# A change to a kernel

A Trainium2 kernel in Tile. Each change is traced through the code before it is run; then its result is given, and at the end why.

## The inputs

From the reference program:

~~~python
D_MODEL = 1024
BATCH = 1
SEQ = 256
DEPTH = 2
N_MIXERS = 2
N_ATTN_LAYERS = (DEPTH + 1) // 2
N_SSD_LAYERS = DEPTH // 2
MEM_LEN = 256
EPS = 1e-6
DA_HEAD_DIM = 64
DA_N_HEADS = D_MODEL // (2 * DA_HEAD_DIM)
DA_QK_WIDTH = DA_N_HEADS * 2 * DA_HEAD_DIM
DA_V_WIDTH = DA_N_HEADS * 2 * DA_HEAD_DIM
DA_IN_WIDTH = 2 * DA_QK_WIDTH + DA_V_WIDTH
Q_BLOCK = 128
ROPE_THETA = 10000.0
SSD_EXPAND = 2
SSD_D_INNER = SSD_EXPAND * D_MODEL
SSD_HEAD_DIM = 64
SSD_N_HEADS = SSD_D_INNER // SSD_HEAD_DIM
SSD_N_GROUPS = 8
SSD_HEADS_PER_GROUP = SSD_N_HEADS // SSD_N_GROUPS
SSD_D_STATE = 128
SSD_CONV_WIDTH = 4
SSD_CONV_DIM = SSD_D_INNER + 2 * SSD_N_GROUPS * SSD_D_STATE
SSD_IN_WIDTH = SSD_D_INNER + SSD_CONV_DIM + SSD_N_HEADS
SSD_CHUNK = 128
XA_N_HEADS = 4
XA_HEAD_DIM = D_MODEL // XA_N_HEADS
FFN_HIDDEN = 2816
kernel_name = "hybrid_diffattn_mamba2_macaron_memxattn"
~~~

The reference program's inputs, by name, type and shape:

~~~text
x: float32 [1, 256, 1024]
mem: float32 [1, 256, 1024]
positions: int32 [1, 256]
ffn1_norm: float32 [2, 1024]
ffn1_w_gate: float32 [2, 1024, 2816]
ffn1_w_up: float32 [2, 1024, 2816]
ffn1_w_down: float32 [2, 2816, 1024]
mix_norm: float32 [2, 1024]
da_w_in: float32 [1, 1024, 3072]
da_lambda_q1: float32 [1, 64]
da_lambda_k1: float32 [1, 64]
da_lambda_q2: float32 [1, 64]
da_lambda_k2: float32 [1, 64]
da_subln: float32 [1, 128]
da_w_out: float32 [1, 1024, 1024]
ssd_w_in: float32 [1, 1024, 6176]
ssd_conv_w: float32 [1, 4, 4096]
ssd_conv_b: float32 [1, 4096]
ssd_dt_bias: float32 [1, 32]
ssd_A_log: float32 [1, 32]
ssd_D: float32 [1, 32]
ssd_gnorm: float32 [1, 2048]
ssd_w_out: float32 [1, 2048, 1024]
xa_norm: float32 [2, 1024]
xa_mem_norm: float32 [2, 1024]
xa_w_q: float32 [2, 1024, 1024]
xa_w_kv: float32 [2, 1024, 2048]
xa_w_o: float32 [2, 1024, 1024]
ffn2_norm: float32 [2, 1024]
ffn2_w_gate: float32 [2, 1024, 2816]
ffn2_w_up: float32 [2, 1024, 2816]
ffn2_w_down: float32 [2, 2816, 1024]
final_norm: float32 [1024]
~~~

## The kernel

This version passes the check below. Parts that the changes do not touch are left out, as marked.

~~~python
from contextlib import ExitStack
import concourse.bass as bass
import concourse.tile as tile
from concourse import mybir
from concourse._compat import with_exitstack
F32 = mybir.dt.float32
F32R = mybir.dt.float32r
BF16 = mybir.dt.bfloat16
I32 = mybir.dt.int32
AF = mybir.ActivationFunctionType
ALU = mybir.AluOpType
AX = mybir.AxisListType
# ... lines 13 to 42 left out
def trunk(ctx, tc, a, out):
# ... lines 44 to 69 left out
    load_x(0)
    warm = slot("warm")
    nc.vector.memset(warm, 0.0)
    cst = const.tile([P, C_W - P], F32, name="cst")
    triu = cst[:, C_TRIU - P:C_TRIU]
    neghalf = const.tile([P, 16], F32, name="neghalf")
    nc.gpsimd.memset(neghalf, -0.5)
    class Pipe:
        def __init__(self):
            self.t = 0.0
            self.q = []
        def after(self, us, f):
            self.q.append((self.t + us, f))
        def pe(self, us):
            self.t += us
            while True:
                due = [e for e in self.q if e[0] <= self.t]
                if not due:
                    return
                self.run(min(due, key=lambda e: e[0]))
        def when(self, us, cond, f):
            self.after(us, lambda: f() if cond() else self.when(0.6, cond, f))
        def run(self, e):
            self.q.remove(e)
            e[1]()
        def need(self, lst, i):
            while i >= len(lst) or lst[i] is None:
                e = min(self.q, key=lambda e: e[0])
                self.t = max(self.t, e[0])
                self.run(e)
            return lst[i]
    pipe = Pipe()
    units = []
    written = []
    class W:
        def __init__(self, src, k0, nk, c0, n):
            self.src, self.k0, self.nk, self.c0, self.n = src, k0, nk, c0, n
            self.t = None
        def load(self, k=None, nk=None):
            if k is None:
                if self.t is not None:
                    return
                k, nk = 0, self.nk
            if self.t is None:
                t = wp.tile([P, 2048], F32, name="w", tag="w")
                self.t = t[:, :self.nk * self.n].rearrange("p (k c) -> p k c", c=self.n)
            r0 = (self.k0 + k) * P
            nc.sync.dma_start(self.t[:, k:k + nk, :], self.src[r0:r0 + nk * P, self.c0:self.c0 + self.n]
                              .rearrange("(k p) c -> p k c", p=P))
    class Pair:
        def __init__(self, parts, k0):
            self.parts, self.k0 = parts, k0
            self.t = None
        def load(self):
            if self.t is not None:
                return
            self.t = wp.tile([P, 2048], F32, name="w", tag="w").rearrange("p (k c) -> p k c", c=512)
            o = 0
            for src, c0, n in self.parts:
                nc.sync.dma_start(self.t[:, :, o:o + n], src[self.k0 * P:(self.k0 + 4) * P, c0:c0 + n]
                                  .rearrange("(k p) c -> p k c", p=P))
                o += n
    class Sum:
        def __init__(self, l, r, into=None):
            self.l, self.r, self.into, self.k0 = l, r, into, 0
            self.t = None
        def load(self):
            if self.t is not None:
                return
            self.l.load()
            if self.into is None:
                self.r.load()
                self.t = wp.tile([P, 2048], F32, name="w", tag="w").rearrange("p (k c) -> p k c", c=512)
            else:
                self.t = self.l.t
            w = self.r
            if self.into == "dma":
                for k in (0, 2):
                    r0 = (w.k0 + k) * P
                    nc.gpsimd.dma_start(self.t[:, k:k + 2, :], w.src[r0:r0 + 2 * P, w.c0:w.c0 + w.n]
# ... lines 150 to 156 stand in the diff
            self.hi = None
        def split(self):
            if self.hi is not None:
                return
            hi = hp.tile([P, 1024], F32R, name="whi", tag="hi")
            lo = hp.tile([P, 1024], F32R, name="wlo", tag="lo")
            ncol = sum(n for _, _, n in self.parts)
            self.hi, self.lo = (t[:, :self.nk * ncol].rearrange("p (k c) -> p k c", c=ncol) for t in (hi, lo))
            o = 0
            for w, c0, n in self.parts:
                w.load()
                src = w.t[:, self.k0 - w.k0:self.k0 - w.k0 + self.nk, c0:c0 + n]
                hv = self.hi[:, :, o:o + n]
                nc.scalar.copy(hv, src)
                self.eng.tensor_tensor(self.lo[:, :, o:o + n], src, hv.bitcast(F32), op=ALU.subtract)
                o += n
    grans = []
    done = [0]
    def ready(n):
        while done[0] < min(len(grans), n):
            grans[done[0]].split()
            done[0] += 1
    def use(gr):
        for g in gr:
            ready(g.at + AHEAD + 1)
            yield g
    def run_units():
        for gs, _ in units:
            for g in gs:
                g.at = len(grans)
                grans.append(g)
        E = mybir.EngineType
        with tc.manual_schedule(engines={E.PE, E.DVE, E.Activation, E.SP}):
            begin(first_norm)
            for gs, f in units[:2]:
                f(*gs)
        for gs, f in units[2:written[0]]:
            f(*gs)
        with tc.manual_schedule(engines={E.PE}):
            for gs, f in units[written[0]:written[1]]:
                f(*gs)
        for gs, f in units[written[1]:]:
            f(*gs)
    def mm3(o, lh, ll, rh, rl, start, stop, onto=False):
        nc.tensor.matmul(o, lhsT=lh, rhs=rh, start=start, stop=False, skip_group_check=onto)
        nc.tensor.matmul(o, lhsT=lh, rhs=rl, start=False, stop=False, skip_group_check=onto)
        nc.tensor.matmul(o, lhsT=ll, rhs=rh, start=False, stop=stop, skip_group_check=onto)
    def proj(kind, src, c0, ncol, norm, name, fins, eng=None):
        nk = 2048 // ncol
        ws = [W(src, k, nk, c0, ncol) for k in range(0, KT, nk)]
        for i, fin in enumerate(fins):
            def run(*gr, fin=fin):
                ps = v2(acc(name))
                for g in use(gr):
                    for k in range(g.nk):
                        kt = g.k0 + k
                        xh, xl = pipe.need(norm.x, kt)
                        for j in range(2):
                            js = slice(j * P, (j + 1) * P)
                            flags = (kt == 0 and j == 0, kt == KT - 1 and j == 1)
                            if kind == "a":
                                mm3(ps[:, j, :], g.hi[:, k, js], g.lo[:, k, js], xh, xl, *flags)
                            else:
                                mm3(ps[:, j, :], xh[:, js], xl[:, js], g.hi[:, k, :], g.lo[:, k, :], *flags)
                        pipe.pe(0.72)
                fin(ps)
            units.append(([Gran(k, 4, (ws[k // nk], 256 * i, 256), eng=eng if k and not i else None) for k in (0, 4)], run))
    def columns(src, c0, norm, name, fins):
        ws = [W(src, k, 4, c0, 512) for k in (0, 4)]
        out = []
        for i, fin in enumerate(fins):
            box = []
            for k0 in (0, 4):
                def step(g, fin=fin, box=box):
                    if not box:
                        box.append(v2(acc(name)))
                    for k in range(g.nk):
                        kt = g.k0 + k
                        xh, xl = pipe.need(norm.x, kt)
                        for j in range(2):
                            js = slice(j * P, (j + 1) * P)
                            mm3(box[0][:, j, :], g.hi[:, k, js], g.lo[:, k, js], xh, xl,
                                kt == 0 and j == 0, kt == KT - 1 and j == 1)
                        pipe.pe(0.72)
                    if g.k0:
                        fin(box[0])
                out.append((Gran(k0, 4, (ws[k0 // 4], 256 * i, 256)), step))
        return out
    def wide(parts, norm, name, fin, eng=None, single=False):
        ws = [[W(src, k, 4, c0, n) for k in range(0, KT, 4)] for src, c0, n in parts]
        def run(*gr):
            ps = [acc(name) for _ in range(2)]
            for g in use(gr):
                for k in range(g.nk):
                    kt = g.k0 + k
                    xh, xl = pipe.need(norm.x, kt)
                    if single and kt < 4:
                        for i, (l, r) in enumerate(((xh, g.hi), (xl, g.hi), (xh, g.lo))):
                            for t in range(2):
                                nc.tensor.matmul(ps[t], lhsT=l[:, t * P:(t + 1) * P], rhs=r[:, k, :],
                                                 start=kt == 0 and i == 0, stop=False)
                        pipe.pe(1.36)
                        continue
                    for t in range(2):
                        ts = slice(t * P, (t + 1) * P)
                        mm3(ps[t], xh[:, ts], xl[:, ts], g.hi[:, k, :], g.lo[:, k, :], kt == 0, kt == KT - 1)
                        pipe.pe(0.68)
            fin(ps)
        cut = [(k, 1) for k in range(KT)] if single else ((0, 2), (2, 2), (4, 2), (6, 2))
        units.append(([Gran(k, nk, *((w[k // 4], 0, n) for w, (_, _, n) in zip(ws, parts)),
                            eng=eng if k in ((3, 5) if single else (6,)) else None) for k, nk in cut], run))
    def stream(parts, norm, name, fin):
        ws = [Pair(parts, k) for k in range(0, KT, 4)]
        ps = []
        def step(g):
            if not ps:
                ps.extend(acc(name) for _ in range(2))
            for k in range(g.nk):
                kt = g.k0 + k
                xh, xl = pipe.need(norm.x, kt)
                for t in range(2):
                    ts = slice(t * P, (t + 1) * P)
                    mm3(ps[t], xh[:, ts], xl[:, ts], g.hi[:, k, :], g.lo[:, k, :], kt == 0, kt == KT - 1)
                    pipe.pe(0.68)
            if kt == KT - 1:
# ... lines 282 to 294 stand in the diff
        def s(i):
            return lambda k: tuple(v[:, k * P:(k + 1) * P] for v in pipe.need(mix, i))
        plan = [(x1, s(0)), (b11, a(0, 0)), (b22, s(1)), (x2, s(2)), (b21, a(0, 1)), (x3, s(3)), (x4, a(1, 1))]
        out = []
        for i in order:
            w, lhs = plan[i]
            for k0 in (0, 2):
                def step(g, i=i, lhs=lhs, k0=k0):
                    if not k0:
                        banks[i] = banks[ONTO[i]] if i in ONTO else acc("seven")
                    for k in range(k0, k0 + 2):
                        lh, ll = lhs(k)
                        mm3(banks[i], lh, ll, g.hi[:, k - k0, :], g.lo[:, k - k0, :], k == 0 and i < 2, k == 3, onto=i in ONTO)
                        pipe.pe(0.68)
                    if k0:
                        for w in {0: (x2, x3), 3: (x4,)}.get(i, ()):
                            w.load()
                        after(i, banks)
                out.append((Gran(w.k0 + k0, 2, (w, 0, 512)), step))
        return out
    def share(hosts, s, counts):
        out, hosts = [], list(hosts)
        for i, n in enumerate(counts):
            out += hosts[:n] + s[2 * i:2 * i + 2]
            hosts = hosts[n:]
        return out + hosts
    def weave(steps):
        def run(*gr):
            for g, (_, f) in zip(use(gr), steps):
                f(g)
        units.append(([g for g, _ in steps], run))
    def down(src, half, ks, lhs, banks, first, last):
        def step(g):
            if not banks:
                banks.extend(acc("out") for _ in range(2))
            for k in range(g.nk):
                kt = g.k0 + k
                for t in range(2):
                    xh, xl = pipe.need(lhs, kt)
                    ts = slice(t * P, (t + 1) * P)
                    mm3(banks[t], xh[:, ts], xl[:, ts], g.hi[:, k, :], g.lo[:, k, :], kt == first, kt == end)
                    pipe.pe(0.68)
                if kt == end:
                    last(half, banks)
        end = ks[-1][0] + ks[-1][1] - 1 if last else -1
        return [(Gran(k, 2, (w, 0, 512)), step) for w in [W(src, k0, nk, half * 512, 512) for k0, nk in ks]
                for k in range(w.k0, w.k0 + w.nk, 2)]
    def out_b(src, nkt, lhs, fin, order, hooks={}):
        banks = [[], []]
        first, last = order[0], order[-1] + 3
        def run(*gr, half):
            if not banks[half]:
                banks[half] += [acc("out") for _ in range(2)]
            for g in use(gr):
                for k in range(g.nk):
                    kt = g.k0 + k
                    for t in range(2):
                        xh, xl = pipe.need(lhs, kt)
                        ts = slice(t * P, (t + 1) * P)
                        mm3(banks[half][t], xh[:, ts], xl[:, ts], g.hi[:, k, :], g.lo[:, k, :], kt == first, kt == last)
                        pipe.pe(0.68)
                    if kt == last:
                        fin(half, banks[half])
        for half, k0 in [(c, k) for k in order for c in range(2)]:
            if (half, k0) in hooks:
                units.append(([], hooks[half, k0]))
            w = W(src, k0, 4, half * 512, 512)
            for k in range(k0, k0 + 4, 2):
                units.append(([Gran(k, 2, (w, 0, 512))], lambda *gr, half=half: run(*gr, half=half)))
    def split_act(dst_hi, dst_lo, src, scale):
        if not isinstance(src, (list, tuple)):
            dst_hi, dst_lo, src, scale = [dst_hi], [dst_lo], [src], [scale]
        for h_, s_, c_ in zip(dst_hi, src, scale):
            nc.scalar.activation(h_, s_, AF.Copy, scale=c_)
        for h_, l_, s_, c_ in zip(dst_hi, dst_lo, src, scale):
            nc.vector.scalar_tensor_tensor(l_, s_, c_, h_.bitcast(F32), op0=ALU.mult, op1=ALU.subtract)
    def rpow(src, scale, n, name, eps=EPS):
        m = sm.tile([P, 16], F32, name="msq", tag="msq")
        nc.vector.tensor_scalar(m[:, :n], src, scale, eps, op0=ALU.mult, op1=ALU.add)
        c = sm.tile([P, 16], F32, name=name, tag=name)
        nc.gpsimd.tensor_tensor(c[:, :n], m[:, :n], neghalf[:, :n], op=ALU.pow)
        return c
    def combine(y, out, waits, pre=()):
# ... lines 378 to 380 left out
        def mix(i, l, r, op):
# ... lines 382 to 391 left out
        steps = [*pre, lambda: mix(0, part(1, 0), part(1, 1), ALU.subtract), lambda: cut(0),
                 lambda: mix(2, 0, part(0, 0), ALU.subtract), lambda: mix(1, 2, part(0, 1), ALU.add), lambda: cut(1),
                 lambda: cut(2), lambda: mix(3, part(0, 0), part(1, 0), ALU.subtract), lambda: cut(3)]
        for f, w in zip(steps, waits):
            pipe.after(w, f)
    class Norm:
# ... lines 398 to 407 left out
        def square(self, c):
# ... lines 409 to 412 left out
            if self.n == 2:
                s = sm.tile([P, 16], F32, name="nsum", tag="nsum")
                nc.vector.tensor_tensor(s[:, 0:2], self.ss[:, 0:2], self.ss[:, 2:4], op=ALU.add)
# ... lines 416 to 431 left out
        def put(self, k, *pss):
# ... lines 433 to 435 left out
            if self.mixes:
                if units and self is not first_norm:
# ... lines 438 to 443 left out
        def blocks(self):
# ... lines 445 to 448 left out
            def full(p):
                for j in range(2):
                    xh, xl = self.x[2 * p + j]
                    nc.vector.tensor_tensor(v2(self.y[p])[:, j, :], xh.bitcast(F32), xl.bitcast(F32), op=ALU.add)
# ... lines 453 to 457 left out
        def add(self, c):
# ... lines 459 to 465 left out
    def upd(scale, norm):
        def fin(c, ps):
            for t in range(2):
                if scale == 1.0:
                    nc.vector.tensor_tensor(h[t][c], ps[t], h[t][c], op=ALU.add)
                else:
                    nc.vector.scalar_tensor_tensor(h[t][c], ps[t], scale, h[t][c], op0=ALU.mult, op1=ALU.add)
            norm.add(c)
        return fin
    cols0 = const.tile([P, KT + 1], F32, name="cols0")
    def begin(norm):
# ... lines 477 to 506 left out
        def second():
# ... lines 508 to 512 left out
        pipe.after(2.7, second)
# ... lines 514 to 516 left out
    first_norm = nrm = Norm(cols0, mixes=True)
# ... lines 518 to 560 left out
    def mem_prep():
# ... lines 562 to 566 left out
        nc.vector.tensor_tensor(mss[:, 4:6], mss[:, 0:2], mss[:, 2:4], op=ALU.add)
        nc.vector.tensor_scalar(mcol[:, 2:4], mss[:, 4:6], 1.0 / D, EPS, op0=ALU.mult, op1=ALU.add)
# ... lines 569 to 586 left out
    def lam_col():
# ... lines 588 to 590 left out
        nc.vector.tensor_reduce(lam[:, 0:2], pr, axis=AX.X, op=ALU.add)
# ... lines 592 to 597 left out
    def rope_tables():
# ... lines 599 to 610 left out
        for step in (2.0 ** 19, 2.0 ** 7, 2.0 ** -5):
            big = 1.5 * 2.0 ** 23 * step
            part = work("part", S)
            v.tensor_scalar(part, rest, big, big, op0=ALU.add, op1=ALU.subtract)
# ... lines 615 to 621 left out
            v.tensor_scalar(k, f, 12582912.0, 12582912.0, op0=ALU.add, op1=ALU.subtract)
            v.tensor_tensor(f, f, k, op=ALU.subtract)
            v.scalar_tensor_tensor(f, part, c2, f, op0=ALU.mult, op1=ALU.add)
            if first:
                v.scalar_tensor_tensor(tot, part, c3, f, op0=ALU.mult, op1=ALU.add)
                first = False
            else:
                v.scalar_tensor_tensor(f, part, c3, f, op0=ALU.mult, op1=ALU.add)
                v.tensor_tensor(tot, tot, f, op=ALU.add)
        v.scalar_tensor_tensor(tot, rest, 1.0 / TWO_PI, tot, op0=ALU.mult, op1=ALU.add)
        k = work("whole2", S)
        v.tensor_scalar(k, tot, 12582912.0, 12582912.0, op0=ALU.add, op1=ALU.subtract)
# ... lines 634 to 636 left out
        v.tensor_scalar(neg, neg, -1.0, 0.25, op0=ALU.mult, op1=ALU.add)
# ... lines 638 to 641 left out
    def ffn_hidden(nm, l, norm, fin, tail, extra=None):
# ... lines 643 to 650 left out
        def gate_fin(c):
            def fin(ps):
                if c == 0:
                    pipe.after(T["gate"], gated(c, ps, 512))
                else:
                    gated(c, ps, 512)()
            return fin
        def up_fin(c, o=0, n=512):
            def fin(ps):
                if o:
                    gated(c, ps, n)()
                us = box.pop(c)
                for t in range(2):
                    nc.vector.scalar_tensor_tensor(us[t][:, :n], ps[t][:, o:o + n], norm.col[:, t:t + 1], us[t][:, :n],
                                                   op0=ALU.mult, op1=ALU.mult)
                pipe.after(T["hid"], lambda: turn(c, us, n))
                extras(c)
            return fin
        def extras(c):
            for i in (2 * c, 2 * c + 1):
                if extra and i in extra:
                    extra[i]()
        def seven_fin(c):
            us, t = {}, {}
            def after(i, b):
                v = nc.vector
                def copy():
                    t[i] = work(f"p{i}")
                    nc.scalar.copy(t[i], b[i])
                def c12():
                    us[0] = t[3]
                    v.tensor_tensor(us[0], b[2], t[3], op=ALU.subtract)
                    nc.scalar.copy(b[2], t[1])
                    nc.scalar.activation(us[0], us[0], AF.Silu, scale=norm.col[:, 0:1])
                def c22():
                    us[1] = t[0]
                    v.tensor_tensor(t[0], t[0], b[5], op=ALU.subtract)
                    nc.scalar.activation(t[0], t[0], AF.Silu, scale=norm.col[:, 1:2])
                    if c == 4:
                        extras(6)
                def up(r):
                    v.scalar_tensor_tensor(us[r], b[i], norm.col[:, r:r + 1], us[r], op0=ALU.mult, op1=ALU.mult)
                    if r:
                        pipe.after(T["hid"], lambda: turn(c, [us[0], us[1]], 512))
                        extras(c)
                pipe.after(0.7, {0: copy, 1: copy, 3: copy, 2: c12, 5: c22, 4: lambda: up(0), 6: lambda: up(1)}[i])
            return after
        def turn(c, us, n):
            for i in range(0, n // P, 2):
                tp = v2(small_ps("htp"))
                for j in range(2):
                    for t in range(2):
                        nc.tensor.transpose(tp[:, j, t * P:(t + 1) * P], us[t][:, (i + j) * P:(i + j + 1) * P], ident)
                hi = v2(slot("hid_hi", F32R))
                lo = v2(slot("hid_lo", F32R))
                nc.scalar.copy(hi, tp)
                nc.vector.tensor_tensor(lo, tp, hi.bitcast(F32), op=ALU.subtract)
                for j in range(2):
                    hid[4 * c + i + j] = (hi[:, j, :], lo[:, j, :])
        wg, wu = a[nm + "_w_gate"][l], a[nm + "_w_up"][l]
        wide([(wg, 0, 512)], norm, "gate", gate_fin(0), **({} if units else dict(single=True, eng=nc.gpsimd)))
        c = HID // 512
        half = stream([(wg, c * 512, 256), (wu, c * 512, 256)], norm, "gateup", up_fin(c, 256, 256))
        five, six = [0, 1, 1, 1, 1, 0, 1], [1, 1, 1, 1, 1, 0, 1]
        if norm is first_norm:
            wide([(wu, 0, 512)], norm, "up", up_fin(0))
            n = half + stream([(wg, 512, 512)], norm, "gate", gate_fin(1)) + stream([(wu, 512, 512)], norm, "up", up_fin(1))
            counts = {2: [5, 1, 1, 1, 1, 1, 1], 3: [1, 1, 2, 1, 1, 1, 1], 4: [1, 1, 1, 1, 1, 1, 1]}
        else:
            n = stream([(wu, 0, 512)], norm, "up", up_fin(0)) + half
            counts = {1: six, 2: five, 3: six, 4: five}
        wd = a[nm + "_w_down"][l]
        def part(half, ps):
            def go():
                for t in range(2):
                    nc.vector.scalar_tensor_tensor(h[t][half], ps[t], 0.5, h[t][half], op0=ALU.mult, op1=ALU.add)
            pipe.after(0.7, go)
        d0 = down(wd, 0, [(0, 4), (20, 2), (4, 4), (8, 4), (12, 4), (16, 4)], hid, [], 0, fin)
        d1 = down(wd, 1, [(0, 4), (20, 2), (4, 4), (8, 4)], hid, [], 0, part)
        for i, j in ((0, 2), (2, 3), (3, 5), (5, 7)):
# ... lines 731 to 737 stand in the diff
        tail = tail(hid, wd)
        weave(steps + d0[7:9] + tail[:1] + d0[9:] + tail[1:])
    def ffn(nm, l, norm, nxt, extra=None):
        fin = upd(0.5, nxt)
        ffn_hidden(nm, l, norm, fin, lambda hid, wd: down(wd, 1, [(12, 4), (16, 4)], hid, [], 12, fin), extra)
    def diff_attention(norm, nxt, kv):
        w_in = a["da_w_in"][0]
        tab = {}
        qk = {}
        ats = {}
        ot = [None] * 8
        held = []
        def tables():
            t = const.tile([P, 6, 32], F32, name="cossinr")
            for i in range(2):
                nc.vector.tensor_scalar(t[:, i, :], cos[:, i, :], norm.col[:, i:i + 1], None, op0=ALU.mult)
                nc.vector.tensor_scalar(t[:, 2 + i, :], sin[:, i, :], norm.col[:, i:i + 1], None, op0=ALU.mult)
            nc.vector.tensor_scalar(t[:, 4:6, :], t[:, 2:4, :], -1.0, None, op0=ALU.mult)
            tab["t"] = t
        def rope(ps, key):
            b4 = [P, 8, 2, 32]
            r = "p (h x f) -> p h x f"
            rot = []
            for t in range(2):
                c, s, n = (tab["t"][:, i + t, :] for i in (0, 2, 4))
                x = ps[t].rearrange(r, x=2, f=32)
                t1, t2 = slot("rt1"), slot("rt2")
                nc.vector.tensor_tensor(t1.rearrange(r, x=2, f=32), x, c.unsqueeze(1).unsqueeze(1).broadcast_to(b4), op=ALU.mult)
                o = t2.rearrange(r, x=2, f=32)
                b3 = [P, 8, 32]
                nc.vector.tensor_tensor(o[:, :, 0, :], x[:, :, 1, :], n.unsqueeze(1).broadcast_to(b3), op=ALU.mult)
                nc.vector.tensor_tensor(o[:, :, 1, :], x[:, :, 0, :], s.unsqueeze(1).broadcast_to(b3), op=ALU.mult)
                nc.gpsimd.tensor_tensor(t1, t1, t2, op=ALU.add)
                rot.append(t1)
            def turn():
                for i in range(2):
                    tp = v2(small_ps("qkt"))
                    for j in range(2):
                        for t in range(2):
                            f = (2 * i + j) * P
                            nc.tensor.transpose(tp[:, j, t * P:(t + 1) * P], rot[t][:, f:f + P], ident)
                    q = v2(slot("qk"))
                    nc.scalar.copy(q, tp)
                    qk[key[0], 2 * key[1] + i] = q
                if key[0] == "k":
                    for i in range(4):
                        pipe.after(T["probs"][i], lambda i=i: probs(2 * key[1] + i // 2, i % 2))
            pipe.after(T["rot"], turn)
        def proj_fin(key):
            def fin(ps):
                if key == ("k", 1):
                    kv.fetch()
                if not tab:
                    def late():
                        tables()
                        rope(ps, key)
                    pipe.after(T["gate"], late)
                    return
                rope(ps, key)
            return fin
        def probs(c, j):
            q, k = qk["q", c], qk["k", c]
            st = sm.tile([P, 16], F32, name="st", tag="st")
            ps = []
            sc = [acc("sc") for _ in range(2)]
            rows = [slice(64 * b, 64 * b + 64) for b in range(2)]
            for b, r in enumerate(rows):
                nc.tensor.matmul(sc[b][:, 0:128], lhsT=q[r, j, 0:128], rhs=k[r, j, 0:128], start=True, stop=False)
            for b, r in enumerate(rows):
                nc.tensor.matmul(sc[b][:, 128:384], lhsT=q[r, j, 128:256], rhs=k[r, j, :], start=False, stop=False)
            for b in range(2):
                nc.tensor.matmul(sc[b].rearrange("p (i k) -> p i k", k=P)[:, 0:3:2, :], lhsT=id_bf, rhs=mask_bf,
                                 start=False, stop=True)
            for b in range(2):
                s = sc[b]
                nc.vector.tensor_reduce(st[:, 2 * b:2 * b + 1], s[:, 0:128], axis=AX.X, op=ALU.max, negate=True)
                nc.vector.tensor_reduce(st[:, 2 * b + 1:2 * b + 2], s[:, 128:384], axis=AX.X, op=ALU.max, negate=True)
                nc.vector.tensor_scalar(st[:, 4 + 2 * b:6 + 2 * b], st[:, 2 * b:2 * b + 2], 0.125, None, op0=ALU.mult)
                p = work("p", 384)
                nc.scalar.activation(p[:, 0:128], s[:, 0:128], AF.Exp, scale=0.125,
# ... lines 818 to 823 left out
            for qb, sl in ((0, slice(0, 128)), (1, slice(128, 384))):
                nc.vector.tensor_scalar(ps[0][:, sl], ps[0][:, sl], st[:, 12 + qb:13 + qb], None, op0=ALU.mult)
                nc.vector.scalar_tensor_tensor(ps[0][:, sl], ps[1][:, sl], st[:, 14 + qb:15 + qb], ps[0][:, sl],
                                               op0=ALU.mult, op1=ALU.add)
# ... lines 828 to 878 left out
        out_b(a["da_w_out"][0], KT, ot, upd(1.0, nxt), (0, 4), {(0, 0): kv.fetch, (0, 4): kv.mix})
# ... lines 880 to 885 left out
    class MemKV:
# ... lines 887 to 897 left out
        def mix(self):
# ... lines 899 to 931 left out
    def cross_attention(l, norm, kv, nxt):
# ... lines 933 to 1009 left out
        weave(share(q, seven((wkv, 1024), (wkv, 1536), kv.x, kv.s, mv_fin()), [2, 1, 1, 2, 1, 1, 0]))
        out_b(a["xa_w_o"][l], KT, ot, upd(1.0, nxt), (4, 0))
    def ssd(norm, nxt, kv):
# ... lines 1013 to 1048 left out
        def dt_steps(pd):
# ... lines 1050 to 1054 left out
            for t in range(2):
                v.tensor_tensor(xd[:, t, :], pd[t], dtb, op=ALU.add)
            v.scalar_tensor_tensor(u, xd, -1.0, xd, op0=ALU.mult, op1=ALU.min)
            tc.keep_in_program_order(nc.scalar.activation(nega, alog, AF.Exp))
            def second():
                nc.scalar.activation(u, u, AF.Exp)
                pipe.after(1.0, third)
            def third():
                v.tensor_scalar(s, u, 2.0, None, op0=ALU.add)
# ... lines 1064 to 1067 left out
                for c in (15, 13, 11, 9, 7, 5, 3):
                    v.scalar_tensor_tensor(dt, dt, 2.0 / c, s2, op0=ALU.add, op1=ALU.mult)
                v.scalar_tensor_tensor(dt, dt, 2.0, s, op0=ALU.add, op1=ALU.mult)
                v.scalar_tensor_tensor(dt, xd, 0.0, dt, op0=ALU.max, op1=ALU.add)
# ... lines 1072 to 1075 left out
            pipe.after(1.0, second)
# ... lines 1077 to 1114 left out
        def conv(ps, ch, name, wait):
# ... lines 1116 to 1124 left out
            def others(j):
                for k in (2, 1, 0):
                    d = 3 - k
                    v.scalar_tensor_tensor(o[:, j, d:], ps[:, j, :S - d], tap(k, j), o[:, j, d:],
                                           op0=ALU.mult, op1=ALU.add)
# ... lines 1130 to 1132 left out
        def silu2(dst, src, keep, eng):
            th = work("th")
            if isinstance(src, list):
                for t in range(2):
                    nc.scalar.activation(th[:, t * S:(t + 1) * S], src[t], AF.Tanh, scale=0.5)
                for t in range(2):
                    v.scalar_tensor_tensor(dst[:, t, :], th[:, t * S:(t + 1) * S], 1.0, src[t], op0=ALU.add, op1=ALU.mult)
            else:
                th = v2(th)
                nc.scalar.activation(th, src, AF.Tanh, scale=0.5)
                eng.scalar_tensor_tensor(dst, th, 1.0, keep, op0=ALU.add, op1=ALU.mult)
# ... lines 1144 to 1158 left out
        def group(g):
# ... lines 1160 to 1209 left out
            def inner():
# ... lines 1211 to 1218 left out
                def go():
# ... lines 1220 to 1222 left out
                    v.tensor_tensor(s["y"], py, s["xn"], op=ALU.add)
                    pipe.when(3.2, lambda: "zs" in s, state)
                pipe.after(evac, go)
            def state():
# ... lines 1227 to 1231 left out
                def gate():
                    yo = work("yo", S)
                    v.scalar_tensor_tensor(r4(yo), r4(pof), 0.5, b4(eacs[:, hs]), op0=ALU.mult, op1=ALU.mult)
                    v.tensor_tensor(y[:, 1, :], y[:, 1, :], yo, op=ALU.add)
# ... lines 1236 to 1284 left out
        out_b(a["ssd_w_out"][0], 16, yt, upd(1.0, nxt), (0, 4, 8, 12), {(1, 4): kv.fetch, (0, 8): kv.prep, (1, 8): kv.mix})
        written.append(len(units))
    def last(norm):
# ... lines 1288 to 1300 left out
        def evac(o, t, q):
            yv = y[t][q // 2][:, q % 2 * 256:q % 2 * 256 + 256]
            nc.vector.scalar_tensor_tensor(yv, o, 0.5, yv, op0=ALU.mult, op1=ALU.add)
# ... lines 1304 to 1306 left out
            if q == 2:
                nc.vector.tensor_reduce(fss[:, 8 + t:9 + t], fss[:, 4 * t:4 * t + 3], axis=AX.X, op=ALU.add)
                nc.vector.tensor_scalar(fss[:, 8 + t:9 + t], fss[:, 8 + t:9 + t], 1.0 / D, EPS,
                                        op0=ALU.mult, op1=ALU.add)
            rc = fss[:, 12 + t:13 + t]
            if q == 3:
                nc.vector.scalar_tensor_tensor(fss[:, 10 + t:11 + t], fss[:, 4 * t + 3:4 * t + 4], 1.0 / D,
                                               fss[:, 8 + t:9 + t], op0=ALU.mult, op1=ALU.add)
# ... lines 1315 to 1379 left out
    data = {nm: np.ascontiguousarray(p[nm]) for nm in _INS}
# ... lines 1381 to 1398 left out
def kernel(**inputs):
# ... lines 1400 to 1403 left out
    for nm, v in _pack(inputs).items():
        arrays[f"in_{nm}_dram"] = v
        aps[nm] = nc.dram_tensor(f"in_{nm}_dram", v.shape, mybir.dt.from_np(v.dtype), kind="ExternalInput").ap()
# ... lines 1407 to 1411 left out
~~~

## The check

Each version is built for the chip and then run in the instruction-level simulator with its race detector on. The run must end, and the outputs must be finite and agree with the reference within bounds. A version can fail by a data race, a semaphore race, a deadlock, NaN or inf, wrong values, a read of memory that it has not written, or a refusal by the build. The simulator fills memory that was never written with NaN and refuses most reads of bytes that still belong to an earlier tile. Tile gives a tile its slot at its first write; tiles of one tag take their slots in the order in which the code first writes them, while other ready work may be reordered; a deadlock over slots is found when the kernel is built.

## Change 1, to the kernel above

~~~diff
--- before.py
+++ after.py
@@ -150,7 +150,11 @@
                                         .rearrange("(k p) c -> p k c", p=P), accum_op=ALU.add)
             else:
                 w.load()
-                nc.vector.tensor_tensor(self.t, self.l.t, w.t, op=ALU.add)
+                if self.into == "dve":
+                    nc.vector.tensor_tensor(self.t, self.l.t, w.t, op=ALU.add)
+                    return
+                for k in range(4):
+                    nc.gpsimd.tensor_tensor(self.t[:, k, :], self.t[:, k, :], w.t[:, k, :], op=ALU.add)
     class Gran:
         def __init__(self, k0, nk, *parts, eng=None):
             self.k0, self.nk, self.parts, self.eng = k0, nk, parts, eng or nc.vector
@@ -282,13 +286,13 @@
                 fin(ps)
         return [(Gran(k, 2, (ws[k // 4], 0, 512)), step) for k in (0, 2, 4, 6)]
     ONTO = {2: 0, 4: 0, 3: 1, 5: 1, 6: 1}
-    def seven(b1, b2, x, mix, after, order=(0, 1, 2, 3, 5, 4, 6), second="dma"):
+    def seven(b1, b2, x, mix, after, order=(0, 1, 2, 3, 5, 4, 6), second="dma", third="dma"):
         b11, b21 = (W(b1[0], k, 4, b1[1], 512) for k in (0, 4))
         b12, b22 = (W(b2[0], k, 4, b2[1], 512) for k in (0, 4))
         x1 = Sum(b11, b12)
         x2 = Sum(x1, b22, second)
         x4 = Sum(x2, b21, "dma")
-        x3 = Sum(b12, b22, "dma")
+        x3 = Sum(b12, b22, third)
         banks = {}
         def a(t, h):
             return lambda k: tuple(v[:, t * P:(t + 1) * P] for v in pipe.need(x, 4 * h + k))
@@ -731,7 +735,8 @@
             n += d0[i:j] + d1[i:j]
         steps = []
         for c, k in counts.items():
-            s = seven((wu, c * 512), (wg, c * 512), norm.x, norm.s, seven_fin(c), (1, 0, 3, 2, 5, 4, 6), "dve")
+            s = seven((wu, c * 512), (wg, c * 512), norm.x, norm.s, seven_fin(c), (1, 0, 3, 2, 5, 4, 6), "dve",
+                      "dve" if norm is first_norm else "dma")
             steps += share(n[:sum(k)], s, k)
             n = n[sum(k):]
         assert not n
~~~

### Trace

1. The diff, hunk by hunk.
 - `Sum.load`: the single VectorE add in the `else` arm becomes two cases. `into == "dve"` keeps the VectorE add over [128, 4, 512] and returns. Anything else that is not "dma" runs four GpSimd adds of [128, 512], with `self.t` as output and first input. Pool tag "w", SBUF only.
 - `seven`: new parameter `third="dma"`, passed to `x3 = Sum(b12, b22, third)`.
 - `ffn_hidden`: the call of `seven` adds an eighth argument, "dve" for the first norm, else "dma".
 No PSUM bank, semaphore or matmul flag is written differently.

2. New names. `third` is a parameter with a default, so callers that pass fewer arguments, such as the one in `cross_attention`, keep "dma". In `ffn_hidden` the positions are b1, b2, x, mix, after, order, second, third, and "dve" with the conditional string fall into the last two. `norm` is a parameter of `ffn_hidden`, and `first_norm` is already compared there in `if norm is first_norm:`. These names resolve.

3. Values of `into` and the arm each takes now:
 - x1: `Sum(b11, b12)`, so `into` is None.
 - x2: "dve" in the FFN, "dma" by default elsewhere.
 - x3: "dve" for the first FFN, "dma" otherwise.
 - x4: "dma".
 Who reaches the new GpSimd loop? "dma" goes to the accumulate DMA and "dve" returns early. Only None is left, so the loop serves x1 and nothing else. The loop's operand choice must therefore be tested with x1.

4. x1 by hand. `self.l.load()` loads b11: a "w" tile of 2048 fp32 elements per partition, seen as [128, 4, 512], filled by an SP DMA. `if self.into is None:` is true, so `self.r.load()` fills b12 in the same way, and then `self.t = wp.tile([P, 2048], F32, name="w", tag="w")` makes a third, separate tile. The `else` with `self.t = self.l.t` is skipped. `w` is b12, and the second `w.load()` returns at once because its `t` is set.

 Now the adds. Formerly `nc.vector.tensor_tensor(self.t, self.l.t, w.t, op=ALU.add)` read b11 and b12 and wrote the third tile. Now, for k = 0, `nc.gpsimd.tensor_tensor(self.t[:, 0, :], self.t[:, 0, :], w.t[:, 0, :])` reads elements 0 to 511 of the third tile and of b12. k = 1 reads elements 512 to 1023, k = 3 reads 1536 to 2047. The four slices are disjoint, so no trip fills what a later one reads.

5. Question: does anything write the third tile before trip k = 0? Between the `wp.tile` call and the loop stand only `w = self.r`, the test for "dma", `w.load()` and the test for "dve". None copies b11 into it. The view is made a line earlier, and no other object holds it before `Sum.load` returns. The aliasing `self.t = self.l.t`, under which an in-place add would be right, belongs to the other values of `into`. b11 is not an operand at all.

 So each of the four instructions has as first input 2048 bytes per partition that this tile never received. The tile gets its slot at its first write, and that write is made by the very instruction that reads it.

6. What lies in those bytes? Tag "w" is shared by every `W`, `Pair` and `Sum`. Before the first `seven`, the FFN has passed two `wide` units over 1024 rows (four "w" tiles) and hosts many `stream` and `down` tiles, so the slot is likely one released by an earlier tile. The read then touches bytes that still belong to that tile, which the simulator refuses. Were the slot fresh, the bytes would be NaN and never written. Both are reads of unwritten memory; the number of slots, in a part left out, decides only which.

7. Is x1 in fact loaded? `plan[0]` is `(x1, s(0))`, and the order (1, 0, 3, 2, 5, 4, 6) contains 0. The step list appends `Gran(w.k0 + k0, 2, (w, 0, 512))` with w = x1 and k0 in (0, 2). `Gran.split` calls `w.load()` for each part, so the loop runs once for each `seven`. The first is c = 2 of the first FFN, which `counts` gives as keys 2, 3 and 4. No branch avoids it.

8. x2 and x3 with "dve". x2 sets `self.t = self.l.t`, the x1 tile, and adds b22 in place: the same as formerly. x3 aliases b12 and adds b22 with equal access patterns, all in SBUF. `for w in {0: (x2, x3), ...}` names x2 before x3, and x2's load loads b22, so x3 finds it present.

9. Legality of the GpSimd add: fp32, SBUF for all three operands, 128 partitions. The Trainium skill's GPSIMD page denies that engine only PSUM here, and each slice is elementwise, so every Q7 core reads and writes its own 16 partitions. Tile supplies the cross-engine waits for the SP load of b12. Neither form nor engine refuses it.

10. Could something fail earlier? The `wide` units at the start use `W` only, and their code is untouched. Tile count in "w" is unchanged: b11, b12, x1, b22 and b21 as formerly, x3 still in place of b12. For the first FFN, b22 is now also read by the x3 add, which is traced before b22's own granules are split, so slot waiting hardly grows.

11. Weighing: the read of the unwritten x1 tile is certain on every schedule and is met at the first `seven` of the first FFN. NaN and wrong sums (b11 missing) would only be consequences of it. A refusal by the build over a tile read without a prior write is a lesser possibility. The forecast is a failure by a read of memory that was never written or still belongs to another tile.

Verdict before the run: it reads memory that it has not written, or goes out of bounds (chance of passing: 2 in 100).

### Result

The version read memory that it had not written, or went out of bounds.

~~~text
RuntimeError: Attempt to read data for sbuf tensor w_586 (id: 142) accessed memory that's potentially conflicting with
  - w_142 (line 114, id: 42)
~~~

## Trying a fix

Step 5 of the trace found this fault, and step 6 its form. The refused tensor `w_586` is likely the x1 tile of the first `seven`, read by the GpSimd add; `w_142` (line 114, in `W.load`) is likely the slot's earlier tile. The repair must make `self.l.t` the first input.

~~~diff
--- before.py
+++ after.py
@@ -155,5 +155,5 @@
                     return
                 for k in range(4):
-                    nc.gpsimd.tensor_tensor(self.t[:, k, :], self.t[:, k, :], w.t[:, k, :], op=ALU.add)
+                    nc.gpsimd.tensor_tensor(self.t[:, k, :], self.l.t[:, k, :], w.t[:, k, :], op=ALU.add)
     class Gran:
         def __init__(self, k0, nk, *parts, eng=None):
~~~

Each GpSimd add now reads b11 and b12, both filled by DMA, and writes its quarter of the third tile, so the four together give the sum that the VectorE add gave. The slices stay within each core's partitions. The remaining risk is the order of slots in tag "w" with the slower release of b11 and b12, and GpSimd adds queued beside the accumulate DMAs; neither adds a tile, so a pass is likely. Chance of passing: 88 in 100.

The patched version passed the check.

The pass confirms the cause: with `self.l.t` as first input, every GpSimd add reads loaded tiles. The patch cures the fault; the patched version was not run on a chip. x1's add stays on GpSimd in four slices and x3's on VectorE in the first FFN, so the change gives up only the in-place form of x1's add. The word "must" before the patch is too strict: a copy of b11 into the third tile ahead of the loop would also give the in-place adds a written input, though that form was not run. The printed `Sum` code shows no other place to mend. Which engine suits x1's add better was not tested.

## Why change 1 failed

The deciding rule, stated in the check and confirmed by the message, is that the simulator refuses most reads of bytes still belonging to an earlier tile through a later tile that has not written them. In the passing kernel the fresh tile was only the output, and both inputs were loaded tiles. By the code's arithmetic a chip would sum stale bytes and b12 in place of b11 and b12, hence wrong values; not run.

The trace in hindsight. Step 5 decided it, with steps 3 and 4, and the patched version bears it out: once b11 is an operand again, the check passes.

These details are false. Step 4 says "`self.l.load()` loads b11". In the first FFN the order (1, 0, ...) puts `plan[1]`, b11 itself, ahead of x1, so b11's tile already exists and that call returns at once. Step 6 counts `down` tiles among those before the first `seven`. By `counts` and `share`, only six `stream` steps of the weave, with three `Pair` tiles, stand ahead of x1's first granule, and no `down` step does. The finding depends on neither.

The recounts hold: 2048 bytes per partition in each slice, four "w" tiles for the two `wide` units, first c = 2.

Step 6 left open whether the slot was recycled or fresh, since the pool's size is left out. The message settles it: the bytes conflict with another tile. It also settles step 11's doubt about a refusal by the build. The patched run showed no second fault.

To carry over. When an add into a separate output is rewritten in place under a mode switch, run each mode value, the default None included, through the branches, and check that the bytes now read have been written before, through the tile itself or through a tile that it aliases.
